# A change to a kernel

A Trainium2 kernel in raw Bass. Each change is traced through the code before it is run; then its result is given, and at the end why.

## The inputs

From the reference program:

~~~python
D_MODEL = 1024
BATCH = 1
SEQ = 512
DEPTH = 2
GRID_W = 64
CTX_LEN = 256
INNER = 2 * D_MODEL
NA_HEADS = 16
NA_DIM = D_MODEL // NA_HEADS
NA_WIDTH = NA_HEADS * NA_DIM
NA_WIN_H = 8
NA_WIN_W = 16
ML_HEADS = 4
ML_DIM = D_MODEL // ML_HEADS
ML_WIDTH = ML_HEADS * ML_DIM
ML_CHUNK = 64
HG_HEADS = 16
HG_KDIM = 128
HG_VDIM = INNER // HG_HEADS
HG_KW = HG_HEADS * HG_KDIM
HG_VW = HG_HEADS * HG_VDIM
HG_CHUNK = 32
ROPE_BASE = 10000.0
EPS = 1e-6
N_AB = (DEPTH + 1) // 2
N_C = DEPTH // 2
AB_SIZES = (NA_WIDTH,) * 4 + (ML_WIDTH,) * 5 + (4 * ML_HEADS,)
C_SIZES = (HG_KW, HG_KW, HG_KW, HG_VW, HG_VW)
AB_IN = sum(AB_SIZES)
C_IN = sum(C_SIZES)
F32 = jnp.float32
DEPTH_2 = 1
CONV_WIDTH = 512
CONV_K = 3
N_HEADS = 8
HEAD_DIM = 64
ATTN_WIDTH = N_HEADS * HEAD_DIM
Q_BLOCK = 128
N_GROUPS = 4
EXPERTS_PER_GROUP = 8
N_EXPERTS = N_GROUPS * EXPERTS_PER_GROUP
TOP_K_IN_GROUP = 2
D_EXPERT = 256
IN_COLS = 3 * CONV_WIDTH + 3 * ATTN_WIDTH + N_HEADS + 2 * D_MODEL
def setup_inputs(seed=0):
    out = dict(first_inputs(seed))
    for name, value in second_inputs(seed + 1).items():
        if name != "x":
            out[name + "_2"] = value
    return out
def setup_inputs(seed=0):
    import zlib
    import numpy as np
    out = dict(_drawn_inputs(seed))
    spreads = {}
    factors = {'q_norm_a': 8.0,
     'k_norm_a': 8.0,
     'rpb_a': 25.435,
     'h_norm_b': 6.044,
     'lb_c': 4.504,
     'h_norm_c': 4.923,
     'norm1_w_2': 5.942,
     'b_forget_2': 37.48,
     'q_norm_w_2': 64.0,
     'k_norm_w_2': 64.0,
     'norm2_w_2': 28.477,
     'b_router_group_2': 59.367,
     'b_router_expert_2': 64.0}
    for name, (base, spread) in spreads.items():
        noise = np.random.default_rng([zlib.crc32(name.encode()), seed]).standard_normal(out[name].shape)
        drawn = base * np.exp(spread * noise) if base else spread * noise
        out[name] = jnp.asarray(drawn.astype(out[name].dtype))
    for name, factor in factors.items():
        out[name] = (out[name] * factor).astype(out[name].dtype)
    return out
~~~

## The kernel

This version passes the check below. Parts that the changes do not touch are left out, as marked.

~~~python
from contextlib import ExitStack
from itertools import islice
import numpy as np
import concourse.bass as bass
from concourse import mybir
F32 = mybir.dt.float32
I32 = mybir.dt.int32
U32 = mybir.dt.uint32
ALU = mybir.AluOpType
ACT = mybir.ActivationFunctionType
AX_X = mybir.AxisListType.X
P = 128
D = 1024
KD = D // P
SEQ, CTX = 512, 256
LT, CT = SEQ // P, CTX // P
NT = LT + CT
NTOK = SEQ + CTX
EPS = 1e-6
NEG = -1e30
GRID_W, GRID_H = 64, SEQ // 64
COLS = P // GRID_H
# ... lines 23 to 26 left out
RPB_PAD = 64
UK = 3 * COLS
ML_HEADS, ML_DIM = 4, 256
# ... lines 30 to 32 left out
NE, DE = 32, 256
# ... lines 34 to 44 left out
    flat = ap.rearrange(f"{names} -> ({names})") if len(ap.shape) > 1 else ap
# ... lines 46 to 56 left out
    def sb(self, name, shape, dt=F32):
        return self.stack.enter_context(self.nc.sbuf_tensor(f"{self.name}_{name}", shape, dt))
    def ps(self, name, shape=(P, 512)):
        return self.stack.enter_context(self.nc.psum_tensor(f"{self.name}_{name}", list(shape), F32))
    def sem(self, name):
        self.sems.append(self.nc.alloc_semaphore(f"{self.name}_{name}"))
        return self.sems[-1]
# ... lines 64 to 71 left out
        zeroed, turned, cols_ready, exp_ready, padded = (
            s.sem(n) for n in ("zeroed", "turned", "cols_ready", "exp_ready", "padded"))
# ... lines 74 to 130 left out
def stage_modulations(nc, a, k):
    NCH, NB = 512, 3
# ... lines 133 to 137 left out
        ps, cols = [s.ps(f"ps{u}") for u in range(2)], [s.ps(f"cols{u}") for u in range(2)]
        w_in = [s.sem(f"w_in{u}") for u in range(NB)]
# ... lines 140 to 197 left out
def stage_norm(nc, k, name, groups, xs, hT, rows=None):
    with Stage(nc, name) as s:
        sq = [s.sb(f"sq{u}", [P, D]) for u in range(2)]
        xn = [s.sb(f"xn{u}", [P, D]) for u in range(2)]
        ss, ms, rstd = s.sb("ss", [P, 2]), s.sb("ms", [P, 2]), s.sb("rstd", [P, 2])
        gain = s.sb("gain", [P, len(groups), KD])
        half = s.sb("half", [P, 1])
        ps = [[s.ps(f"ps{u}{h}") for h in range(2)] for u in range(2)]
# ... lines 206 to 210 left out
        KH = KD // 2
# ... lines 212 to 286 left out
def stage_attention_a(nc, a, k, yT):
    HD = 64
    KINDS = {0: (0, (1, 2)), 1: (256, (0, 1, 2)), 2: (256, (0, 1, 2)), 3: (640, (0, 1))}
    ORDER = [*range(LT, NT), *range(LT)]
    def near_tiles(t):
        return list(range(max(0, t - 1), min(LT, t + 2))) if t < LT else []
    with Stage(nc, "na") as s:
        flat = yT[:, :, :].rearrange("p c n -> p (c n)")
# ... lines 295 to 299 left out
        ss, ms, rstd, half = (s.sb(n, [P, 4]) for n in ("ss", "ms", "rstd", "half"))
# ... lines 301 to 304 left out
        u_rev, bias = s.sb("u_rev", [P, 2, GRID_H, UK]), s.sb("bias", [P, 2, 896])
# ... lines 306 to 310 left out
        proj, qko = s.ps("proj"), s.ps("qko")
# ... lines 312 to 314 left out
        w_in = [s.sem(f"w_in{u}") for u in range(2)]
# ... lines 316 to 344 left out
        def following(g):
            return (g[0], g[1] + 1)
        with nc.Block() as block:
            @block.sync
            def _(sp):
                src = a["w_in_ab"][0].rearrange("(k p) n -> p k n", p=P)
                def load(g):
                    i, c = g
                    for seg in range(4):
                        sp.dma_start(w[c % 2][:, :, seg, :], src[:, :, bass.ds(i * (2 * P) + (c * P + seg * D), P)])\
                            .then_inc(w_in[c % 2], 16)
                def load_bias(g):
                    i, c = g
                    size = RPB_H * RPB_PAD
                    for h in range(2):
                        for r in range(GRID_H):
                            first = i * (4 * size) + ((2 * c + h) * size + r * RPB_PAD)
# ... lines 362 to 383 left out
            def _(pe):
                def project(g, j, half):
                    if half == 0:
                        if j == 0:
                            pe.wait_ge(w_in[g[1] % 2], g[0] * 64 + (g[1] // 2 + 1) * 64)
                        pe.wait_ge(proj_free, at(g, 7, j + 1))
                    for kk in range(half * KD // 2, (half + 1) * KD // 2):
                        mm = pe.matmul(proj[:, 0:3 * P], token_tile(kk, ORDER[j]), w[g[1] % 2][:, kk, 0:3, :],
                                       start=kk == 0, stop=kk == KD - 1)
                    if half == 1:
                        mm.then_inc(proj_ready, 1)
                def project_z(g, part):
                    if part == 0:
                        out, c0, n, src = scores[2][:, 0:CTX], SEQ, CTX, k["hT"]
                    else:
                        out, c0, n, src = proj[:, :], 0, SEQ, h_cols
# ... lines 400 to 403 left out
                def turn_qk(g, j):
                    pe.wait_ge(qk_normed, at(g, NT, j + 1))
                    for b in range(2):
                        tr = pe.transpose(qko[:, b * P:(b + 1) * P], qkn[j % 2][:, 2 * b:2 * b + 2, :], k["ident"][:, :])
                    tr.then_inc(qk_turned, 1)
# ... lines 409 to 496 left out
            def _(act):
# ... lines 498 to 501 left out
                def take(g, j):
                    act.wait_ge(proj_ready, at(g, NT, j + 1))
                    dst = qkv[g[1] % 2][:, ORDER[j], :]
                    act.activation(dst, proj[:, 0:3 * P], ACT.Copy).then_inc(proj_free, 1)
                    act.drain()
                    act.activation(squares[:, :, :], dst[:, 0:2 * P].rearrange("p (h d) -> p h d", d=HD), ACT.Square)\
                        .then_inc(squares_ready, 1)
                def store_qk(g, j):
                    u, to = g[1] % 2, slice(ORDER[j] * P, (ORDER[j] + 1) * P)
                    act.wait_ge(qk_turned, at(g, NT, j + 1))
                    act.activation(qT[u][:, to], qko[:, 0:P], ACT.Copy, scale=qw[:, 0:1])
                    act.activation(kT[u][:, to], qko[:, P:2 * P], ACT.Copy, scale=kw[:, 0:1]).then_inc(qk_stored, 1)
# ... lines 514 to 536 left out
                def turn(g, last=False):
                    nxt = following(g)
                    def exps(t):
                        nw = len(near_tiles(t)) * P
                        act.wait_ge(max_ready, at(g, NT, t + 1))
                        for h in range(2):
# ... lines 543 to 545 left out
                            ex = act.activation(p[t % 2][:, h, nw:nw + CTX], scores[2 + h][:, 0:CTX], ACT.Exp,
                                                bias=nm[:, t, h:h + 1], accum_out=sums[:, t, h:h + 1])
# ... lines 548 to 585 left out
            def _(dve):
# ... lines 587 to 603 left out
                def make_bias(g):
                    dve.wait_ge(u_flipped, at(g, 2, 2))
                    for h in range(2):
                        table = scores[h][:, 0:384].rearrange("p (a t c) -> p t a c", a=GRID_H, t=3)
                        for t in (0, 1, 3):
                            first, tiles = KINDS[t]
# ... lines 610 to 621 left out
                def turn(g, last=False):
                    nxt = following(g)
                    def maxima(t):
# ... lines 625 to 627 left out
                        if nw:
                            first = KINDS[t][0]
# ... lines 630 to 640 left out
                    def scale(t):
                        nw = len(near_tiles(t)) * P
                        dve.wait_ge(exp_ready, at(g, NT, t + 1))
# ... lines 644 to 656 left out
                    def store_y(t):
                        dst = yT[:, bass.ds(g[0] * 2 + g[1], 1), :].squeeze(1)
                        dve.wait_ge(o_ready, at(g, NT, t + 1))
                        dve.sem_inc(k["apart"], 1)
                        if t < LT:
                            dst = dst[:, 0:SEQ].rearrange("p (r c) -> p r c", c=GRID_W)[:, :, COLS * t:COLS * (t + 1)]
# ... lines 663 to 690 left out
SEQ_TILE = [j + CT if j < LT else j - LT for j in range(NT)]
def stage_mlstm(nc, a, k, yT):
# ... lines 693 to 701 stand in the diff
        if t < CT:
            return [(t * P, CTX)]
        return [(0, NTOK)] if t == CT else [(0, CTX), (t * P, NTOK)]
# ... lines 705 to 714 stand in the diff
        e_all, pT = s.sb("e", [P, 4, NTOK]), s.sb("pT", [P, NTOK])
        e = [[e_all[:, 2 * u + d, :] for d in range(2)] for u in range(2)]
        den, rden = s.sb("den", [P, NU, 2]), s.sb("rden", [P, NU, 2])
        gated, y, sq = s.sb("gated", [P, DH]), s.sb("y", [P, DH]), s.sb("sq", [P, DH])
        ss, ms, rstd, half = (s.sb(n, [P, NU]) for n in ("ss", "ms", "rstd", "half"))
        bg = s.sb("bg", [P, 1])
        flat = k["xs"][:, :, :].rearrange("p t d -> p (t d)")
# ... lines 722 to 729 stand in the diff
        wg = e_all[:, 2:4, :].rearrange("p x n -> p (x n)")[:, 0:KD * P].rearrange("p (k c) -> p k c", k=KD)
# ... lines 731 to 798 stand in the diff
                def take_turn():
# ... lines 800 to 822 stand in the diff
                    for x in range(2):
                        for b in range(KB):
                            tr = pe.transpose(turn[:, (2 * x + b) * P:(2 * x + b + 1) * P],
                                              qk[j % 2][:, x, b * P:(b + 1) * P], k["ident"][:, :])
                    tr.then_inc(qk_turned, 1)
                def score(i, n):
                    if n == 0:
                        pe.wait_ge(qk_stored, (i + 1) * NT)
# ... lines 831 to 838 left out
                    mm.then_inc(scores_ready, 1)
# ... lines 840 to 848 left out
                    tr.then_inc(pT_ready, 1)
# ... lines 850 to 856 stand in the diff
                        mm = pe.matmul(o_ps[:, 0:DH], pT[:, b * P:(b + 1) * P], v[i % 2][:, b, :], start=b == 0,
                                       stop=b == keys_of(t) - 1)
                    mm.then_inc(pv_ready, 1)
                def turn_y(i, t):
                    pe.wait_ge(y_ready, i * NU + t + 1)
                    take_turn()
                    for b in range(KB):
                        tr = pe.transpose(turn[:, b * P:(b + 1) * P], y[:, b * P:(b + 1) * P], k["ident"][:, :])
                    tr.then_inc(y_turned, 1)
                pe.wait_ge(gate_in, 16 * 8)
                pe.wait_ge(zeroed, 3)
                for c0, n in ((0, SEQ), (SEQ, CTX)):
                    for kk in range(KD):
# ... lines 870 to 885 stand in the diff
                            project(*at)
# ... lines 887 to 890 left out
                        for at in islice(left, 1):
                            project(*at)
                        if n >= 1:
                            values(i, n - 1)
                        for at in left:
# ... lines 896 to 898 left out
                turn_y(ML_HEADS - 1, NU - 1)
            @block.scalar
            def _(act):
                def store_qk(i, j):
                    at = slice(SEQ_TILE[j] * P, SEQ_TILE[j] * P + P)
                    ps = turn[:, :].rearrange("p (x b c) -> p x b c", x=2, b=KB)
                    act.wait_ge(qk_turned, i * NT + (j + 1))
# ... lines 906 to 924 stand in the diff
                        act.wait_ge(diag_ready, 2 * (i + 1))
                    if i * NU + n >= 2:
                        act.wait_ge(pT_ready, i * NU + n - 1)
                    for d, ranges in enumerate(([fwd_range(n)], bwd_ranges(n))):
                        bias = k["m_cols"][:, n, d, i:i + 1]
                        for lo, hi in ranges:
                            for c0, c1, src in ((lo, min(hi, n * P), ab[d]),
                                                (max(lo, n * P), min(hi, (n + 1) * P), abd[d]),
                                                (max(lo, (n + 1) * P), hi, ab[d])):
                                if c0 < c1:
                                    act.activation(e[n % 2][d][:, c0:c1], src[:, c0:c1], ACT.Exp, bias=bias)
                    act.drain().then_inc(exp_ready, 1)
# ... lines 937 to 941 left out
                def store_pT(i, t):
                    hf = keys_of(t) // 2
                    act.wait_ge(pT_ready, i * NU + t + 1)
                    act.activation(pT[:, hf * P:2 * hf * P], pT_ps[1][:, 0:hf * P], ACT.Copy).then_inc(pT_stored_act, 1)
                def square(i, t):
                    act.wait_ge(gated_ready, i * NU + t + 1)
                    act.activation(sq[:, :], gated[:, :], ACT.Square, accum_out=ss[:, t:t + 1]).then_inc(squares_ready, 1)
                def store_y(i, t):
                    act.wait_ge(y_turned, i * NU + t + 1)
                    tok = (t - CT) * P if t >= CT else SEQ + t * P
                    for b in range(KB):
                        row = ROW["h_norm_b"] + i * KB + b
                        act.activation(yT[:, KD + i * KB + b, tok:tok + P], turn[:, b * P:(b + 1) * P], ACT.Copy,
                                       scale=k["vecT"][:, row:row + 1])
                    act.drain().then_inc(turn_free, 1)
                act.wait_ge(g_ready, 1)
                act.activation(t0, g, ACT.Abs)
                act.drain()
# ... lines 960 to 974 stand in the diff
                            take(*at)
                        if n == 0 and i >= 1:
                            store_y(i - 1, NU - 1)
                        if n >= 1:
# ... lines 979 to 995 stand in the diff
            def _(pool):
# ... lines 997 to 1005 left out
                def mask_diagonals(i):
                    pool.wait_ge(a_in, 32 * (i + 1))
                    for d in range(2):
                        pool.tensor_tensor(abd[d][:, :].rearrange("p (t c) -> p t c", c=P),
                                           ab[d][:, :].rearrange("p (t c) -> p t c", c=P),
                                           tri[:, d, :].unsqueeze(1).to_broadcast([P, NT, P]), ALU.add)\
                            .then_inc(diag_ready, 1)
                mask_diagonals(0)
                for i in HEADS:
                    for t in range(NU):
                        if t == NU - 2 and i + 1 < ML_HEADS:
                            mask_diagonals(i + 1)
                        pool.wait_ge(means_ready, i * NU + t + 1)
                        pool.tensor_tensor(rstd[:, t:t + 1], ms[:, t:t + 1], half[:, 0:1], ALU.pow).then_inc(rstd_ready, 1)
            @block.vector
            def _(dve):
                def in_order(dst, src, d0, s0, back):
                    for at, to in ((slice(SEQ, NTOK), slice(0, CTX)), (slice(0, SEQ), slice(CTX, NTOK))):
# ... lines 1024 to 1039 stand in the diff
                            dve.tensor_tensor(rot[:, :, r, :], src[:, :, 1 - r, :], sin[:, j, :, :], ALU.mult)
                        dve.drain()
                        for r, op in enumerate((ALU.subtract, ALU.add)):
                            last = dve.tensor_tensor(dst[:, :, r, :], dst[:, :, r, :], rot[:, :, r, :], op)
                        if x == 0:
# ... lines 1045 to 1064 stand in the diff
                    dve.wait_ge(scores_ready, i * NU + n + 1)
                    lo, hi = fwd_range(n)
                    dve.tensor_tensor_reduce(ef[:, lo:hi], s_ps[:, lo:hi], ef[:, lo:hi], 1.0, 0.0, ALU.mult, ALU.add,
                                             den[:, n, 0:1])
                    for x, (lo, hi) in enumerate(bwd_ranges(n)):
# ... lines 1070 to 1085 left out
                    for lo, hi in ([(n * P, (n + 1) * P)] if n < CT else [(0, CTX), (n * P, (n + 1) * P)]):
# ... lines 1087 to 1089 left out
                def store_pT(i, t):
                    hf = keys_of(t) // 2
                    dve.wait_ge(pT_ready, i * NU + t + 1)
# ... lines 1093 to 1106 stand in the diff
                dve.wait_ge(gates_ready, 1)
                dve.tensor_scalar(g[:, 0:SEQ], s_ps[:, 0:SEQ], bg[:, 0:1], None, ALU.add)
                dve.tensor_scalar(g[:, SEQ:NTOK], s_ps[:, SEQ:NTOK], bg[:, 0:1], None, ALU.add).then_inc(g_ready, 1)
# ... lines 1110 to 1112 left out
                dve.scalar_tensor_tensor(out=t1, in0=g, scalar=0.0, in1=t0, op0=ALU.min, op1=ALU.subtract)
                dve.drain()
# ... lines 1115 to 1127 stand in the diff
                    cp = dve.tensor_copy(a_out[32:36, at], r_lf[32:36, at][:, ::-1])
                cp.then_inc(a_ready, 1)
                dve.drain()
# ... lines 1131 to 1147 stand in the diff
                                                 s_ps[:, t * P:(t + nt) * P].rearrange("p (t q c) -> p t q c", t=nt, q=4)
                                                 [:, :, :, 0:4])
# ... lines 1150 to 1156 stand in the diff
                            finish(i - 1, NU - 1)
                        if n >= 2:
                            finish(i, n - 2)
                        for at in islice(left, 1):
                            take(*at)
                        if n >= 1:
                            store_pT(i, n - 1)
                        for at in islice(left, 1):
                            take(*at)
# ... lines 1166 to 1172 left out
def stage_output(nc, k, name, lhs, w_dram, chunks, tiles, gates, reload=()):
    NW = 256
    with Stage(nc, name) as s:
# ... lines 1176 to 1180 left out
        w_in = [s.sem(f"w_in{u}") for u in range(2)]
        diag_ready, spread, stored, products_ready, added, x_in = (
            s.sem(n) for n in ("diag_ready", "spread", "stored", "products_ready", "added", "x_in"))
        n_t = len(tiles)
        half = KD // 2
        with nc.Block() as block:
            @block.sync
            def _(sp):
                src = w_dram.rearrange("(k p) n -> p k n", p=P)
                sp.dma_start(w[0][:, :, :], src[:, :, 0:NW]).then_inc(w_in[0], 16)
                for dst, x in reload:
                    sp.dma_start(dst, x).then_inc(x_in, 16)
                sp.dma_start(w[1][:, :, :], src[:, :, NW:2 * NW]).then_inc(w_in[1], 16)
                for u in range(2):
                    sp.wait_ge(products_ready, n_t * (u + 1))
                    sp.dma_start(w[u][:, :, :], src[:, :, (u + 2) * NW:(u + 3) * NW]).then_inc(w_in[u], 16)
            @block.tensor
            def _(pe):
                pe.wait_ge(diag_ready, 1)
# ... lines 1200 to 1205 left out
                with pe.Fori(0, 2) as i:
                    for u in range(2):
                        pe.wait_ge(w_in[u], i * 16 + 16)
# ... lines 1209 to 1216 left out
            def _(dve):
# ... lines 1218 to 1221 left out
                dve.drain().then_inc(diag_ready, 1)
# ... lines 1223 to 1241 left out
def stage_gla(nc, a, k, yT):
# ... lines 1243 to 1247 left out
    with Stage(nc, "gla") as s:
# ... lines 1249 to 1255 left out
        qq, kk = [s.sb(f"qq{n}", [P, 2, SEQ]) for n in range(2)], [s.sb(f"kk{n}", [P, 2, SEQ]) for n in range(2)]
        ka = [[s.sb(f"ka{n}{u}", [P, SEQ]) for u in range(2)] for n in range(2)]
        masks = s.sb("masks", [P, NW, P], I32)
        own = s.sb("own", [P, SEQ])
# ... lines 1260 to 1263 left out
        ss, ms, rstd = s.sb("ss", [P, LT]), s.sb("ms", [P, LT]), s.sb("rstd", [P, LT])
        sq, y = s.sb("sq", [P, P]), s.sb("y", [P, LT, P])
        bank = [s.ps(f"bank{n}") for n in range(8)]
        lev, o_ps, t_ps = bank[0:2], bank[2], bank[3]
# ... lines 1268 to 1286 left out
        def following(h):
            return (h[0], h[1] + 1)
# ... lines 1289 to 1731 left out
        ps = [[s.ps(f"ps_{n}{h}") for n in ("x", "b", "c")] for h in range(2)]
        f_ps = s.ps("f_ps")
        w_in, f_in = [s.sem(f"w_in{n}") for n in range(2)], s.sem("f_in")
# ... lines 1735 to 1741 left out
                def load(n, col):
                    for x in range(3):
                        sp.dma_start(w[n][:, :, x, :], src[:, :, bass.ds(col + x * 512, P)]).then_inc(w_in[n], 16)
# ... lines 1745 to 1814 left out
def stage_attention_2(nc, a, k, ybT, f_rows):
    HD, PAIRS = 64, 4
    OFF = [0, 1, 3, 6]
    PACK = 10 * P
    units = [(t, h) for t in range(LT) for h in range(2)]
    NU = len(units)
# ... lines 1821 to 1823 left out
        ss, ms, rstd, half = (s.sb(n, [P, 4]) for n in ("ss", "ms", "rstd", "half"))
# ... lines 1825 to 1828 left out
        bias = s.sb("bias", [P, 2, PACK])
# ... lines 1830 to 1834 left out
        proj, qk_ps, pT_ps = banks[0:4], banks[4:6], banks[6:8]
        s_ps, o_ps, yT_ps = banks[0:2], banks[2:4], banks[4:6]
        w_in, f_in, const_in = s.sem("w_in"), s.sem("f_in"), s.sem("const_in")
# ... lines 1838 to 1853 left out
                def load(pair):
                    for x in range(3):
                        sp.dma_start(w[:, :, x, :], src[:, :, bass.ds(pair * P + (1536 + x * 512), P)])\
                            .then_inc(w_in, 16)
                    for h in range(2):
                        sp.dma_start(fb[h][:, :], f_rows[bass.ds(pair * 2 + h, 1), :].to_broadcast([P, SEQ]))\
                            .then_inc(f_in, 16)
# ... lines 1861 to 1871 left out
                    def turn_qk(j):
                        pe.wait_ge(qk_normed, i * LT + (j + 1))
                        if j >= 2:
                            pe.wait_ge(qk_stored, i * LT + (j - 1))
                        for b in range(2):
                            tr = pe.transpose(qk_ps[j % 2][:, b * P:(b + 1) * P],
                                              qkn[j % 2][:, 2 * b:2 * b + 2, :], k["ident"][:, :])
                        tr.then_inc(qk_turned, 1)
# ... lines 1880 to 1926 left out
                    def store_qk(j):
                        act.wait_ge(qk_turned, i * LT + (j + 1))
                        act.activation(qT[:, j * P:(j + 1) * P], qk_ps[j % 2][:, 0:P], ACT.Copy, scale=qw[:, 0:1])
                        act.activation(kT[:, j * P:(j + 1) * P], qk_ps[j % 2][:, P:2 * P], ACT.Copy, scale=kw[:, 0:1])\
                            .then_inc(qk_stored, 1)
# ... lines 1932 to 2028 left out
        ps = [[s.ps(f"{n}{h}") for n in ("gc", "ga", "pa", "pb")] for h in range(2)]
        w_in = [s.sem(f"w_in{n}") for n in range(2)]
        gates_ready, products_ready, exp_ready, e_read, merged = (
            s.sem(n) for n in ("gates_ready", "products_ready", "exp_ready", "e_read", "merged"))
# ... lines 2033 to 2037 left out
                def load(n, chunk):
                    for x in range(2):
                        sp.dma_start(wg[n][:, x, :, :], src[:, :, bass.ds(chunk * P + (3080 + x * D), P)])\
                            .then_inc(w_in[n], 16)
                        sp.dma_start(wo[n][:, x, :, :], outs[x][:, :, bass.ds(chunk * P, P)]).then_inc(w_in[n], 16)
# ... lines 2043 to 2090 left out
def stage_router(nc, a, k, o):
    NG, EG = 4, 8
# ... lines 2093 to 2100 left out
        sel, first, second = s.sb("sel", [P, LT, NG]), s.sb("first", [P, LT, EG]), s.sb("second", [P, LT, EG])
        mg, v1, v2, dv, ex, sg, rg, w1, w2 = (s.sb(n, [P, LT]) for n in ("mg", "v1", "v2", "dv", "ex", "sg", "rg",
                                                                         "w1", "w2"))
        chosen = [s.sb(f"chosen{n}", [P, LT, NE]) for n in range(2)]
        both, place, far = s.sb("both", [P, LT, NE]), s.sb("place", [P, LT, NE]), s.sb("far", [P, LT, NE])
# ... lines 2106 to 2113 left out
        ps, rank_ps, count_ps, code_ps = s.ps("ps"), s.ps("rank_ps"), s.ps("count_ps"), s.ps("code_ps")
        both_ready, ranks_ready, slots_ready, codes_ready = (
            s.sem(n) for n in ("both_ready", "ranks_ready", "slots_ready", "codes_ready"))
        products_ready, diff_ready, exp_ready, group_ready, group_exp = (
            s.sem(n) for n in ("products_ready", "diff_ready", "exp_ready", "group_ready", "group_exp"))
# ... lines 2119 to 2275 left out
        s.iota, s.before, s.table = s.sb("iota", [P, 8]), s.sb("before", [P, P]), s.sb("table", [P, 210])
# ... lines 2277 to 2286 left out
def stage_experts(nc, a, k, o, weights):
    FC = DE // P
    KH = KD // 2
    order = pair_order()
# ... lines 2291 to 2478 left out
    order, m, o = [], 0, 0
# ... lines 2480 to 2487 left out
def stage_norm_rows(nc, k, xs, hT, o, a):
    mod, nw = MOD_B2 + 24, ROW["norm2_w_2"]
    KH = KD // 2
    with Stage(nc, "norm_2") as s:
        sq, h = s.sb("sq", [P, D]), [s.sb(f"h{t}", [P, D]) for t in range(LT)]
        ss, ms, rstd, half = s.sb("ss", [P, LT]), s.sb("ms", [P, LT]), s.sb("rstd", [P, LT]), s.sb("half", [P, 1])
# ... lines 2494 to 2497 left out
        (sums_ready, mean_ready, rstd_ready, diag_ready, spread, row_ready, h_ready, turned, rows_saved) = (
            s.sem(n) for n in ("sums_ready", "mean_ready", "rstd_ready", "diag_ready", "spread", "row_ready", "h_ready",
                               "turned", "rows_saved"))
# ... lines 2501 to 2619 left out
    y_tile = lambda c, j: k["yT"][:, c, j * P:(j + 1) * P]
# ... lines 2621 to 2678 left out
def program(nc, a):
    with ExitStack() as ctx:
        def sb(name, shape, dt=F32):
            return ctx.enter_context(nc.sbuf_tensor(name, shape, dt))
        k = {"xs": sb("xs", [P, NT, D]), "hT": sb("hT", [P, KD, NTOK]), "ident": sb("ident", [P, P]),
             "vecT": sb("vecT", [P, NVEC]), "biasT": sb("biasT", [P, NMOD]), "modT": sb("modT", [P, NMOD, 3]),
             "silu_c": sb("silu_c", [P, KD, 3]), "lbT": sb("lbT", [P, 2, HG_HEADS]),
             "yT": sb("yT", [P, INNER // P, NTOK]),
             "m_cols": sb("m_cols", [P, NT, 4, ML_HEADS]),
             "a_rows": nc.dram_tensor("a_rows", (2, ML_HEADS, NTOK), F32, kind="Internal").ap(),
             "xn_rows": nc.dram_tensor("xn_rows", (SEQ, D), F32, kind="Internal").ap(),
             "y_rows": nc.dram_tensor("y_rows", (2 * SEQ, D), F32, kind="Internal").ap(),
# ... lines 2691 to 2714 left out
~~~

## The check

Each version is built for the chip and then run in the instruction-level simulator with its race detector on. The run must end, and the outputs must be finite and agree with the reference within bounds. A version can fail by a data race, a semaphore race, a deadlock, NaN or inf, wrong values, a read of memory that it has not written, or a refusal by the build. The simulator fills memory that was never written with NaN and refuses most reads of bytes that still belong to an earlier tile. The race detector takes semaphore waits and drains, with what follows from them, as order. Queue order serves between TensorE's matmuls and transposes, except in the row-tile case below; on another engine it does not order a compute instruction's write after an earlier compute instruction's read, whatever the distance. It also counts as data races, when nothing orders them, two engines on one PSUM bank and 32-partition quadrant, reads included; two matmuls from different row tiles of one tiling mode into one bank and quadrant; and two Pool instructions in which different Q7 cores both read or both write the same 16 partitions, the cores being counted from each operand's start partition. A wait on an engine's compute instruction covers its earlier compute instructions. Most reads of SBUF or PSUM bytes last written under another tensor's name are refused, padding included.

## Change 1, to the kernel above

~~~diff
--- before.py
+++ after.py
@@ -693,9 +693,10 @@
     DH, KB = ML_DIM, ML_DIM // P
     NU = NT
     HEADS = range(ML_HEADS)
-    PIECES = ((4, 5), (6, 7), (8,))
-    NG, LEAD = 3 * NT, 2 * NT
-    SHARE = (3, 3, 3, 3, 2, 2, 2)
+    SECTIONS = ((4, 5), (6,), (7, 8))
+    LEAD = [(c, j) for c in range(2) for j in range(NT)]
+    SPLIT = (1, 1, 2, 1, 2, 2, 3)
+    UNIT_TILE = [j + LT if j < CT else j - CT for j in range(NT)]
     def fwd_range(t):
         return (0, (t + 1) * P)
     def bwd_ranges(t):
@@ -705,10 +706,10 @@
     def keys_of(t):
         return CT if t < CT else NT
     with Stage(nc, "ml") as s:
-        w = [s.sb(f"w{u}", [P, KD, 512]) for u in range(2)]
+        w = [s.sb(f"w{c}", [P, KD, DH * len(SECTIONS[c])]) for c in range(3)]
         cos, sin = s.sb("cos", [P, LT, 2, 64]), s.sb("sin", [P, LT, 2, 64])
         qk, rot = [s.sb(f"qk{u}", [P, 2, DH]) for u in range(2)], s.sb("rot", [P, 2, 2, 64])
-        ex = [yT[:, 2 * KD - 1, u * DH:(u + 1) * DH] for u in range(2)]
+        ex = s.sb("ex", [P, 2 * DH])
         ab = [s.sb(f"ab{d}", [P, NTOK]) for d in range(2)]
         abd = [s.sb(f"abd{d}", [P, NTOK]) for d in range(2)]
         tri = s.sb("tri", [P, 2, P])
@@ -722,8 +723,8 @@
         part = [flat[:, n * KB * NTOK:(n + 1) * KB * NTOK] for n in range(4)]
         qT = [s.sb(f"qT{u}", [P, KB, NTOK])[:, :, :] for u in range(2)]
         kT = [s.sb("kT", [P, KB, NTOK])[:, :, :], part[0].rearrange("p (b n) -> p b n", b=KB)]
-        v, so, sz = ([s.sb(n, [P, NT, DH])[:, :, :], part[x].rearrange("p (t d) -> p t d", t=NT)]
-                     for x, n in ((1, "v"), (2, "so"), (3, "sz")))
+        v = [s.sb("v", [P, NT, DH])[:, :, :], part[1].rearrange("p (t d) -> p t d", t=NT)]
+        soz = flat[:, 2 * KB * NTOK:4 * KB * NTOK].rearrange("p (t x d) -> p t x d", t=NT, x=2)
         g, t0, t1 = (flat[:, n * NTOK:(n + 1) * NTOK] for n in range(3))
         r_lf, r_i, b_sum, m_run, ones = (flat[0:36, n * NTOK:(n + 1) * NTOK] for n in range(3, 8))
         a_out, rows = e_all[0:36, 0, :], e_all[:, 1, :]
@@ -731,68 +732,64 @@
         proj, turn, o_ps = [s.ps(f"proj{u}") for u in range(2)], s.ps("turn"), s.ps("o")
         s_ps, pT_ps = s.ps("s_ps", (P, 1024)), [s.ps(f"pT_ps{u}") for u in range(2)]
         const_in, a_in, gate_in, a_saved = (s.sem(n) for n in ("const_in", "a_in", "gate_in", "a_saved"))
-        w_in = [s.sem(f"w_in{u}") for u in range(2)]
-        (proj_ready, rotated, qk_turned, qk_stored, vo_exp, ex_free, z_exp, z_done, diag_ready, turn_free, scores_ready,
+        w_in = [s.sem(f"w_in{c}") for c in range(3)]
+        (proj_ready, rotated, qk_turned, qk_stored, v_stored, sig_ready, z_done, diag_ready, turn_free, scores_ready,
          exp_ready, den_ready, wb_scaled, w_ready, pT_ready, pT_stored_dve, pT_stored_act, pv_ready, gated_ready,
          squares_ready, means_ready, rstd_ready, y_ready, y_turned) = (s.sem(n) for n in (
-             "proj_ready", "rotated", "qk_turned", "qk_stored", "vo_exp", "ex_free", "z_exp", "z_done", "diag_ready",
+             "proj_ready", "rotated", "qk_turned", "qk_stored", "v_stored", "sig_ready", "z_done", "diag_ready",
              "turn_free", "scores_ready", "exp_ready", "den_ready", "wb_scaled", "w_ready", "pT_ready", "pT_stored_dve",
              "pT_stored_act", "pv_ready", "gated_ready", "squares_ready", "means_ready", "rstd_ready", "y_ready",
              "y_turned"))
         (zeroed, gates_ready, g_ready, ln_ready, a_ready, bm_ready, em_ready, rows_ready, rows_turned, cols_ready) = (
             s.sem(n) for n in ("zeroed", "gates_ready", "g_ready", "ln_ready", "a_ready", "bm_ready", "em_ready",
                                "rows_ready", "rows_turned", "cols_ready"))
-        def group(i, m):
-            return (i, m // NT, m % NT)
-        def groups_of(i, n):
-            first = LEAD + NG * i + sum(SHARE[:n])
-            return iter([divmod(x, NG) for x in range(first, first + SHARE[n]) if x < NG * ML_HEADS])
-        def loaded(piece):
-            return sum(16 * len(PIECES[x % 3]) for x in range(piece % 2, piece + 1, 2))
+        def following(i, n):
+            own = [(i, 2, n)] if n < NU else []
+            first = sum(SPLIT[:n])
+            return own + [(i + 1, c, j) for c, j in LEAD[first:first + SPLIT[n]] if i + 1 < ML_HEADS]
+        order = [(0, c, j) for c, j in LEAD] + [g for i in HEADS for n in range(NU + 1) for g in following(i, n)]
+        place = {g: n for n, g in enumerate(order)}
+        def places(c, i):
+            return [place[(i, c, j)] for j in range(NT)]
         with nc.Block() as block:
             @block.sync
             def _(sp):
                 src = a["w_in_ab"][0].rearrange("(k p) n -> p k n", p=P)
-                def load(piece):
-                    for n, x in enumerate(PIECES[piece % 3]):
-                        c0 = piece // 3 * DH + x * D
-                        sp.dma_start(w[piece % 2][:, :, n * DH:(n + 1) * DH], src[:, :, c0:c0 + DH])\
-                            .then_inc(w_in[piece % 2], 16)
+                def load(i, c):
+                    for n, x in enumerate(SECTIONS[c]):
+                        sp.dma_start(w[c][:, :, n * DH:(n + 1) * DH], src[:, :, i * DH + x * D:i * DH + x * D + DH])\
+                            .then_inc(w_in[c], 16)
                 def load_a(head):
                     for d in range(2):
                         sp.dma_start(ab[d][:, :], k["a_rows"][d, head:head + 1, :].to_broadcast([P, NTOK]))\
                             .then_inc(a_in, 16)
-                def load_next(piece):
-                    sp.wait_ge(proj_ready, NT * (piece - 1))
-                    load(piece)
+                def load_next(i, c):
+                    if i < ML_HEADS:
+                        sp.wait_ge(proj_ready, max(places(c, i - 1)) + 1)
+                        load(i, c)
                 sp.wait_ge(zeroed, 2)
                 wsrc = a["w_in_ab"][0][:, 9 * D:9 * D + 16].rearrange("(k p) n -> p k n", p=P)
                 bias = a["b_gate_ab"].rearrange("a n -> n a")
                 for q in range(4):
                     sp.dma_start(wg[:, :, 32 * q:32 * q + 4], wsrc[:, :, 4 * q:4 * q + 4]).then_inc(gate_in, 16)
                     sp.dma_start(bg[32 * q:32 * q + 4, :], bias[4 * q:4 * q + 4, :]).then_inc(gate_in, 16)
-                load(0)
+                load(0, 0)
                 sp.dma_start(cos[:, :, :, :], a["rope_cos"]).then_inc(const_in, 16)
                 sp.dma_start(sin[:, :, :, :], a["rope_sin"]).then_inc(const_in, 16)
                 sp.dma_start(tri[:, :, :], a["tri"]).then_inc(const_in, 16)
-                load(1)
+                load(0, 1)
+                load(0, 2)
                 sp.wait_ge(a_ready, 1)
                 for d in range(2):
                     sp.dma_start(k["a_rows"][d], a_out[32 * d:32 * d + 4, :]).then_inc(a_saved, 16)
-                load_next(2)
                 sp.wait_ge(a_saved, 32)
                 load_a(0)
-                load_next(3)
-                load_next(4)
+                load_next(1, 0)
+                load_next(1, 1)
                 for i in HEADS:
-                    for piece in (3 * i + 5, 3 * i + 6):
-                        if piece < 3 * ML_HEADS:
-                            load_next(piece)
-                    if i + 1 < ML_HEADS:
-                        sp.wait_ge(exp_ready, NU * (i + 1))
-                        load_a(i + 1)
-                    if 3 * i + 7 < 3 * ML_HEADS:
-                        load_next(3 * i + 7)
+                    load_next(i + 2, 0)
+                    load_next(i + 1, 2)
+                    load_next(i + 2, 1)
             @block.tensor
             def _(pe):
                 turns = iter(range(1000))
@@ -800,23 +797,20 @@
                     n = next(turns)
                     if n >= 1:
                         pe.wait_ge(turn_free, n)
-                def wait_used(i, c, j):
-                    pe.wait_ge((rotated, vo_exp, z_done)[c], i * NT + j + 1)
-                def project(i, m):
-                    _, c, j = group(i, m)
-                    width = DH * len(PIECES[c])
+                def project(i, c, j):
+                    n = place[(i, c, j)]
+                    width, tok = DH * len(SECTIONS[c]), UNIT_TILE[j] if c == 2 else j
                     if j == 0:
-                        pe.wait_ge(w_in[(3 * i + c) % 2], loaded(3 * i + c))
-                    if m >= 2:
-                        wait_used(*group(i, m - 2))
-                    elif i >= 1:
-                        wait_used(*group(i - 1, NG + m - 2))
+                        pe.wait_ge(w_in[c], 16 * len(SECTIONS[c]) * (i + 1))
+                    if n >= 2:
+                        i2, c2, j2 = order[n - 2]
+                        pe.wait_ge((rotated, v_stored, z_done)[c2], i2 * NT + j2 + 1)
                     for kk in range(KD):
-                        mm = pe.matmul(proj[m % 2][:, 0:width], k["hT"][:, kk, j * P:(j + 1) * P],
-                                       w[(3 * i + c) % 2][:, kk, 0:width], start=kk == 0, stop=kk == KD - 1)
+                        mm = pe.matmul(proj[n % 2][:, 0:width], k["hT"][:, kk, tok * P:(tok + 1) * P],
+                                       w[c][:, kk, 0:width], start=kk == 0, stop=kk == KD - 1)
                     mm.then_inc(proj_ready, 1)
-                    if 1 <= m <= NT:
-                        turn_qk(i, m - 1)
+                    if n >= 1 and order[n - 1][1] == 0:
+                        turn_qk(order[n - 1][0], order[n - 1][2])
                 def turn_qk(i, j):
                     pe.wait_ge(rotated, i * NT + (j + 1))
                     take_turn()
@@ -850,7 +844,7 @@
                 def values(i, t):
                     pe.wait_ge(pT_stored_dve, i * NU + t + 1)
                     pe.wait_ge(pT_stored_act, i * NU + t + 1)
-                    pe.wait_ge(vo_exp, (i + 1) * NT)
+                    pe.wait_ge(v_stored, (i + 1) * NT)
                     if i * NU + t >= 1:
                         pe.wait_ge(gated_ready, i * NU + t)
                     for b in range(keys_of(t)):
@@ -870,16 +864,16 @@
                         mm = pe.matmul(s_ps[:, c0:c0 + n], wg[:, kk, :], k["hT"][:, kk, c0:c0 + n], start=kk == 0,
                                        stop=kk == KD - 1)
                 mm.then_inc(gates_ready, 1)
-                for m in range(LEAD):
-                    project(0, m)
-                    if m == 8:
+                for c, j in LEAD:
+                    project(0, c, j)
+                    if (c, j) == (1, 2):
                         pe.wait_ge(rows_ready, 1)
                         for t in range(NT):
                             tr = pe.transpose(s_ps[:, t * P:(t + 1) * P], rows[:, t * P:(t + 1) * P], k["ident"][:, :])
                         tr.then_inc(rows_turned, 1)
                 for i in HEADS:
                     for n in range(NU + 1):
-                        left = groups_of(i, n)
+                        left = iter(following(i, n))
                         if n < NU:
                             score(i, n)
                         for at in islice(left, 1):
@@ -906,19 +900,28 @@
                     act.activation(qT[i % 2][:, :, at], ps[:, 0], ACT.Copy)
                     act.activation(kT[i % 2][:, :, at], ps[:, 1], ACT.Copy, scale=DH ** -0.5).then_inc(qk_stored, 1)
                     act.drain().then_inc(turn_free, 1)
-                def take(i, m):
-                    _, c, j = group(i, m)
-                    if c >= 1:
-                        act.wait_ge(proj_ready, NG * i + m + 1)
-                        q = 2 * NT * i + m - NT
-                        if c == 1:
-                            act.activation(v[i % 2][:, SEQ_TILE[j], :], proj[m % 2][:, 0:DH], ACT.Copy)
-                        if q >= 2:
-                            act.wait_ge(ex_free, q - 1)
-                        ps = proj[m % 2][:, DH:2 * DH] if c == 1 else proj[m % 2][:, 0:DH]
-                        act.activation(ex[q % 2], ps, ACT.Exp, scale=-1.0).then_inc(vo_exp if c == 1 else z_exp, 1)
-                    if 1 <= m <= NT:
-                        store_qk(i, m - 1)
+                def take(i, c, j):
+                    n = place[(i, c, j)]
+                    ps = proj[n % 2]
+                    if c == 1:
+                        act.wait_ge(proj_ready, n + 1)
+                        act.activation(v[i % 2][:, SEQ_TILE[j], :], ps[:, 0:DH], ACT.Copy).then_inc(v_stored, 1)
+                    if c == 2:
+                        act.wait_ge(proj_ready, n + 1)
+                        if i * NT + j >= 1:
+                            act.wait_ge(z_done, i * NT + j)
+                        act.activation(ex[:, :], ps[:, :], ACT.Exp, scale=-1.0)
+                        act.drain()
+                        act.activation(ex[:, :], ex[:, :], ACT.Ln, bias=1.0)
+                        act.drain()
+                        act.activation(soz[:, j, :, :].rearrange("p x d -> p (x d)"), ex[:, :], ACT.Exp, scale=-1.0)\
+                            .then_inc(sig_ready, 1)
+                    if n >= 1 and order[n - 1][1] == 0:
+                        store_qk(order[n - 1][0], order[n - 1][2])
+                def load_a(i):
+                    act.wait_ge(exp_ready, NU * i)
+                    for d in range(2):
+                        act.dma_start(ab[d][:, :], k["a_rows"][d, i:i + 1, :].to_broadcast([P, NTOK])).then_inc(a_in, 16)
                 def decays(i, n):
                     if n == 0:
                         act.wait_ge(cols_ready, 1)
@@ -960,15 +963,15 @@
                 act.activation(t1, t0, ACT.Exp, scale=-1.0)
                 act.drain()
                 act.activation(t0, t1, ACT.Ln, bias=1.0).then_inc(ln_ready, 1)
-                for m in range(LEAD):
-                    take(0, m)
-                    if m == 3:
+                for c, j in LEAD:
+                    take(0, c, j)
+                    if (c, j) == (0, 3):
                         act.wait_ge(bm_ready, 1)
                         act.activation(r_i, b_sum, ACT.Exp, scale=-1.0).then_inc(em_ready, 1)
                 decays(0, 0)
                 for i in HEADS:
                     for n in range(NU + 1):
-                        left = groups_of(i, n)
+                        left = iter(following(i, n))
                         if n < NU:
                             scale_back(i, n)
                         for at in islice(left, 1):
@@ -979,17 +982,19 @@
                             store_pT(i, n - 1)
                         if n + 1 < NU:
                             decays(i, n + 1)
+                        if n + 2 == NU and i + 1 < ML_HEADS:
+                            load_a(i + 1)
                         if n == NU and i + 1 < ML_HEADS:
                             decays(i + 1, 0)
                         for at in islice(left, 1):
                             take(*at)
-                        if n >= 2 and SHARE[n] == 2:
+                        if n >= 2 and len(following(i, n)) < 3:
                             store_y(i, n - 2)
                         if n >= 1:
                             square(i, n - 1)
                         for at in left:
                             take(*at)
-                        if n >= 2 and SHARE[n] == 3:
+                        if n >= 2 and len(following(i, n)) >= 3:
                             store_y(i, n - 2)
                 store_y(ML_HEADS - 1, NU - 1)
             @block.gpsimd
@@ -1024,16 +1029,16 @@
                         x = src[s0:s0 + 4, at]
                         dve.tensor_copy(dst[d0:d0 + 4, to], x[:, ::-1] if back else x)
                 def rotate(i, j):
-                    m = j
-                    dve.wait_ge(proj_ready, NG * i + m + 1)
+                    n = place[(i, 0, j)]
+                    dve.wait_ge(proj_ready, n + 1)
                     if i * NT + j >= 2:
                         dve.wait_ge(qk_turned, i * NT + j - 1)
                     if j >= LT:
-                        dve.tensor_copy(qk[j % 2][:, :, :], proj[m % 2][:, :].rearrange("p (x d) -> p x d", x=2))\
+                        dve.tensor_copy(qk[j % 2][:, :, :], proj[n % 2][:, :].rearrange("p (x d) -> p x d", x=2))\
                             .then_inc(rotated, 1)
                         return
                     for x in range(2):
-                        src = proj[m % 2][:, x * DH:(x + 1) * DH].rearrange("p (h r f) -> p h r f", h=2, r=2)
+                        src = proj[n % 2][:, x * DH:(x + 1) * DH].rearrange("p (h r f) -> p h r f", h=2, r=2)
                         dst = qk[j % 2][:, x, :].rearrange("p (h r f) -> p h r f", h=2, r=2)
                         dve.tensor_tensor(dst, src, cos[:, j, :, :].unsqueeze(2).to_broadcast([P, 2, 2, 64]), ALU.mult)
                         for r in range(2):
@@ -1045,20 +1050,13 @@
                             dve.drain()
                     last.then_inc(rotated, 1)
                     dve.drain()
-                def take(i, m):
-                    _, c, j = group(i, m)
+                def take(i, c, j):
                     if c == 0:
                         rotate(i, j)
-                        return
-                    q = 2 * NT * i + m - NT
-                    dst = (so if c == 1 else sz)[i % 2][:, SEQ_TILE[j], :]
-                    dve.wait_ge(vo_exp if c == 1 else z_exp, i * NT + j + 1)
-                    dve.tensor_scalar(dst, ex[q % 2], 1.0, None, ALU.add).then_inc(ex_free, 1)
-                    dve.drain()
-                    dve.reciprocal(dst, dst)
                     if c == 2:
-                        dve.drain()
-                        dve.tensor_tensor(dst, proj[m % 2][:, 0:DH], dst, ALU.mult).then_inc(z_done, 1)
+                        dve.wait_ge(sig_ready, i * NT + j + 1)
+                        dve.tensor_tensor(soz[:, j, 1, :], proj[place[(i, c, j)] % 2][:, DH:2 * DH], soz[:, j, 1, :], ALU.mult)\
+                            .then_inc(z_done, 1)
                 def weigh(i, n):
                     ef, eb = e[n % 2]
                     dve.wait_ge(exp_ready, i * NU + n + 1)
@@ -1093,14 +1091,16 @@
                     dve.tensor_copy(pT[:, 0:hf * P], pT_ps[0][:, 0:hf * P]).then_inc(pT_stored_dve, 1)
                 def gate(i, t):
                     dve.wait_ge(pv_ready, i * NU + t + 1)
-                    dve.tensor_tensor(gated[:, :], o_ps[:, 0:DH], so[i % 2][:, t, :], ALU.mult).then_inc(gated_ready, 1)
+                    dve.tensor_tensor(gated[:, :], o_ps[:, 0:DH], soz[:, t, 0, :], ALU.mult).then_inc(gated_ready, 1)
                 def mean(i, t):
                     dve.wait_ge(squares_ready, i * NU + t + 1)
                     dve.tensor_scalar(ms[:, t:t + 1], ss[:, t:t + 1], 1.0 / DH, EPS, ALU.mult, ALU.add)\
                         .then_inc(means_ready, 1)
                 def finish(i, t):
                     dve.wait_ge(rstd_ready, i * NU + t + 1)
-                    dve.scalar_tensor_tensor(out=y[:, :], in0=gated[:, :], scalar=rstd[:, t:t + 1], in1=sz[i % 2][:, t, :],
+                    if i * NU + t >= 1:
+                        dve.wait_ge(y_turned, i * NU + t)
+                    dve.scalar_tensor_tensor(out=y[:, :], in0=gated[:, :], scalar=rstd[:, t:t + 1], in1=soz[:, t, 1, :],
                                              op0=ALU.mult, op1=ALU.mult).then_inc(y_ready, 1)
                     dve.drain()
                 dve.wait_ge(zeroed, 3)
@@ -1115,13 +1115,13 @@
                 for d in range(2):
                     in_order(r_lf, t1, 32 * d, 32 + 64 * d, d == 1)
                     in_order(r_i, g, 32 * d, 64 * d, d == 1)
-                take(0, 0)
+                take(0, 0, 0)
                 dve.drain()
                 dve.tensor_tensor_scan(b_sum, ones, r_lf, 0.0, ALU.mult, ALU.add)
                 dve.drain()
                 dve.tensor_tensor(r_lf, r_i, b_sum, ALU.subtract)
                 dve.drain()
-                take(0, 1)
+                take(0, 0, 1)
                 dve.tensor_tensor_scan(m_run, r_lf, r_lf, 0.0, ALU.max, ALU.max)
                 dve.tensor_copy(a_out[0:4, :], r_lf[0:4, :])
                 for at in (slice(0, CTX), slice(CTX, NTOK)):
@@ -1131,17 +1131,17 @@
                 dve.tensor_tensor(b_sum, b_sum, m_run, ALU.add)
                 dve.tensor_scalar(r_lf, m_run, -1.0, None, ALU.mult)
                 dve.drain().then_inc(bm_ready, 1)
-                take(0, 2)
-                take(0, 3)
+                take(0, 0, 2)
+                take(0, 0, 3)
                 dve.wait_ge(em_ready, 1)
                 for q, src in enumerate((r_lf, r_i)):
                     dve.tensor_copy(rows[64 * q:64 * q + 4, :], src[0:4, :])
                     for at in (slice(0, CTX), slice(CTX, NTOK)):
                         cp = dve.tensor_copy(rows[64 * q + 32:64 * q + 36, at], src[32:36, at][:, ::-1])
                 cp.then_inc(rows_ready, 1)
-                for m in range(4, LEAD):
-                    take(0, m)
-                    if m == 9:
+                for c, j in LEAD[4:]:
+                    take(0, c, j)
+                    if (c, j) == (1, 3):
                         dve.wait_ge(rows_turned, 1)
                         for t, nt in ((0, 4), (4, 2)):
                             cp = dve.tensor_copy(k["m_cols"][:, t:t + nt, :, :],
@@ -1150,7 +1150,7 @@
                         cp.then_inc(cols_ready, 1)
                 for i in HEADS:
                     for n in range(NU + 1):
-                        left = groups_of(i, n)
+                        left = iter(following(i, n))
                         if n < NU:
                             weigh(i, n)
                         if n == 0 and i >= 1:
~~~

### Trace

1. The hunks in order.
 - Constants: PIECES, NG, LEAD and SHARE become SECTIONS, a LEAD list of 12 groups, SPLIT and UNIT_TILE.
 - Buffers: `w` becomes three tensors, `ex` its own tensor of 512 columns, `v` keeps two buffers, and `so`/`sz` become one `soz` in the upper half of `xs`.
 - Semaphores: `w_in` has three; `vo_exp`, `ex_free` and `z_exp` go; `v_stored` and `sig_ready` come.
 - Order: `following`, `order`, `place`. The SP loads change, and `load_a` for heads 1 to 3 moves to ScalarE.
 - PE: `project` indexes `proj` by place. ACT: `take` forms the sigmoid by Exp, Ln, Exp. The `store_y` condition changes.
 - DVE: `take` only rotates or multiplies z, and `finish` gains a wait on `y_turned`.

2. Space. `w` was 2 x 16384 = 32768 bytes a partition and is now 16384 + 8192 + 16384 = 40960. `so` and `sz` give back 2 x 6144, and `ex` adds 2048. The net is 2048 bytes less. Semaphores: three removed, two named ones added and one `w_in` added, so equal. PSUM tensors are unchanged.

3. Group order. SPLIT sums to 12 = len(LEAD). For heads 0 to 2, `following` has lengths 2,2,3,2,3,3,3; for head 3 it has 1 six times, then 0. Head 0 places are 0..11 for LEAD, 12 = (0,2,0), 13 = (1,0,0), 14 = (0,2,1), 15 = (1,0,1), then (0,2,2), (1,0,2), (1,0,3). All three engines walk these lists in order, so `proj_ready >= n + 1` names the right matmul.

4. `proj` reuse. Project n waits on order[n-2]. For c=0 `rotated` follows the DVE reads, with drains before the last operation. For c=1 `v_stored` sits on the only read. For c=2 `z_done` sits on the DVE read, and that waited `sig_ready`, after ACT's read and two drains. ACT and DVE therefore never read that bank together, and PE comes after both. Could the third project of a turn block? At turns below `NU` it waits for the first group's `z_done`, issued by DVE before `store_pT`; at turn 6 it waits for the first group's `v_stored`, issued by ACT in its first take. ACT makes its first take just after `scale_back`. No circle appears there.

5. Turn bank order. `turn_qk` goes with the project after a c=0 group, and `store_qk` uses the same test. At n=2 PE turns (1,0,1) at its first project and (1,0,2) at its third; n=3 turns (1,0,3) at its first; n=4 turns (1,0,4) at its first and (1,0,5) at its third. ACT matches. `store_y` for length 3 comes after the last take. For lengths below 3 the last loop is empty, so its place among the turn users is still after all takes. PE's turn_y call for n>=2 is in the left-out lines; PE's remaining code after `for at in left:` is unchanged. At n=0 no qk turn occurs, so `store_y(i - 1, NU - 1)` has no rival there.

6. qk double buffer. `rotate(1,3)` at n=2 waits for `qk_turned` 6+2 = 8, the turn of (1,0,1), issued at PE's first project of n=2. `rotate(1,2)` needs the turn of (1,0,0), made at n=1. Both are earlier in PE's stream.

7. Weights. `load_next(1,0)` waits for proj_ready 6 and `load_next(1,1)` for 12. Then (2,0) waits for (1,0,5) at turn 4, (1,2) for (0,2,5) at turn 5, and (2,1) for (1,1,5) at turn 6. Project (1,2,0) comes after all of these. The waits are 16*len*(i+1), full sums, and the next load is issued only after matmuls that waited for the previous one. No mixed increments.

8. `soz` bytes. It is columns 3072..6143 of `xs`, over `r_i`, `b_sum`, `m_run`, `ones`; kT[1] and v[1] end at 3072. Can ACT's first write destroy setup rows? `decays(0, 0)` waits `cols_ready`, incremented by DVE after its reads of `r_lf` and `r_i`, and stands before take(0,2,0). Names agree, as all are views of `xs`.

9. `soz` has one copy. Is head i's slot still needed when head i+1 writes it? Slot 0: ACT waits for z_done of (i,5), issued at turn 5 after finish(i,3), hence after finish(i,0). Slot 5, read last by finish(i,5) at turn 0 of the next head, is rewritten at its turn 5 after z_done of (i+1,4). In between, slot j waits for z_done of (i+1,j-1), while finish(i,j) was two turns after turn j. Closed. Tokens: slot j holds tile UNIT_TILE[j] (4,5,0,1,2,3), and `gate` and `finish` index by unit t. `v` keeps SEQ_TILE.

10. Same-engine order. `finish(i,t)` reads z written by DVE. It waits `rstd_ready`, which follows `means_ready` from a later DVE instruction, so the product is covered. `gate` reads the o half after DVE waited `sig_ready` a turn before. `ex`: the drains order the three activations, and the next write waits for `z_done`, which follows `sig_ready` on the last reader.

11. Removed drains and waits. DVE takes for c=1 are now empty, so nothing printed stands between the `m_cols` copy and `weigh(0,0)`. Is a read of `m_cols` there unordered? `weigh` first waits `exp_ready`, produced by ACT after `cols_ready`, so the copy is complete. For `s_ps`, PE's score(0,0) overwrites what DVE copied. The removed `ex_free` chain reached only the take at m=9, before that copy, so it never gave this order. The lines of `score` that could hold the wait are left out and unchanged. In steady state the old head 3 had no groups from n=2 on, so the hidden waits there did not lean on the removed ones.

12. The wait added to `finish`. `finish(i,n-2)` needs turn_y(i,n-3), late in PE's turn n-1. That needs y_ready(n-3), finished by DVE in turn n-1, and a turn bank freed by ACT in that turn or an earlier one. When ACT puts `store_y` before `square`, y_turned(n-2) depends on DVE's finish(n-2), not on square(n-1). At turn 0, finish(i-1,5) needs turn_y(i-1,4) from turn 6; at turn 2, finish(i,0) needs the turn of (i-1,5) from turn 0. No cycle, and the write of `y` now follows PE's read.

13. `load_a` on ACT. At n=4, after decays(i,5), exp_ready is 6(i+1), raised by drains, so ACT's reads of `ab` are over. Pool's read of `ab` precedes `diag_ready`, which ACT waited for. The DRAM rows are ordered through `a_saved`, SP, `a_in`, Pool and `diag_ready`. Pool waits 32(i+2) before rewriting `abd`, which follows ACT's last `abd` reads. Pool stops at t=4 for this, after rstd(3), so ACT can get there. The Trainium skill's DMA page allows ACT as an HWDGE issuer and demands the full count for completion; the waits use full sums.

14. `v`. v[(i+1)%2] is written from turn 4 of head i, after a matmul issued later than values(i-1,5). The Trainium skill's tensor page says matmuls complete in program order. `values(i)` waits for 6(i+1).

15. Values. exp(-ln(1+exp(-x))) is the sigmoid. z comes from `proj[:, DH:2*DH]`, section 8, and o from section 7. Widths 512 and 256 fit one bank.

16. Weighing. The riskiest new access is the single `soz` rewritten one head later, closed by `act.wait_ge(z_done, i * NT + j)`. The left-out PE and DVE turn lines leave a small residue. No fault was found, so the forecast is a pass.

Verdict before the run: it passes the check (chance of passing: 86 in 100).

### Result

The version passed the check. It also gave the right result on a Trainium2 chip.

## Why change 1 passed

A near version failed with a data race:

~~~text
RaceCondition: Single-core race (core 0)
WRITE(ml_y) without proper synchronization with prior op READ(ml_y) which is PE instruction #2183, but this WRITE is only synchronized with PE instructions through #2174.
Prior Instruction I-4310 :  PE Matmult wait:S[ml_turn_free]>=15 out=[dt.float32@ml_turn_set:[[512, 128], [1, 128]]] in=[dt.float32@ident_set:[[128, 128], [1, 128]], dt.float32@ml_y_set:[[256, 128], [1, 128]]] start_tensor_calc=True stop_tensor_calc=True is_transpose=True tile_size=(128, 128) tile_position=(0, 0) 
[cut]
~~~

From that version to this one:

~~~diff
--- before.py
+++ after.py
@@ -1099,4 +1099,6 @@
                 def finish(i, t):
                     dve.wait_ge(rstd_ready, i * NU + t + 1)
+                    if i * NU + t >= 1:
+                        dve.wait_ge(y_turned, i * NU + t)
                     dve.scalar_tensor_tensor(out=y[:, :], in0=gated[:, :], scalar=rstd[:, t:t + 1], in1=soz[:, t, 1, :],
                                              op0=ALU.mult, op1=ALU.mult).then_inc(y_ready, 1)
~~~

The easiest place to break is the single `y` tile: `finish(0,4)` writes it while PE may still be in `turn_y(0,3)`. At turns below `NU`, `weigh` waits `scores_ready` before `finish`. That increment comes from a score issued after the earlier transposes. Turn 6 has no score.

There the order hung on `store_y` standing before `square` on ScalarE. The passing kernel had this with `SHARE[5] == 2`: `y_turned` was waited for before the square, then came `squares_ready`, `means_ready`, `rstd_ready`. Now `following(0, 5)` holds 1 + 2 = 3 groups, so `len(following(i, n)) >= 3` puts `store_y(0,3)` after `square(0,4)`. The chain then reaches PE only through `values(0,4)`.

The message fits. Recounted turn uses make `S[ml_turn_free]>=15` the wait of `turn_y(0,3)`. One project of 8 matmuls lies between the values and that transpose, so #2174 is likely the last values matmul and #2183 the first transpose (2174 + 8 + 1). The added `dve.wait_ge(y_turned, i * NU + t)` requires 4 there and covers it. The deciding rule comes from the check's text and the message: a wait on an engine's compute instruction covers that instruction and the engine's earlier compute instructions, not its later ones. The near version was not run on a chip.

The trace in hindsight. The forecast was right. Step 12 touched the deciding line: "the write of `y` now follows PE's read". It tested the new wait mainly for a cycle and did not find that the regrouping had moved `store_y(0,3)` behind `square(0,4)`; step 5 weighed that move only for the turn bank. Step 16 ranked `soz` as riskiest, while the near version's run shows `y` was the exposed tile. Steps 5 and 12 rested partly on left-out PE lines for where `turn_y` stands, and step 11 on the left-out waits of `score`. The pass settles the deadlock doubt of step 12 and the `s_ps` doubt of step 11.

To carry over. When a change regroups work per turn and the group count picks the place of a step such as `store_y`, recheck each single-buffered tile whose reuse was ordered only through that place, above all in the last turn, where another wait falls away.
